# Modulated mixing block and convolutional gated FFN over eight cores

A Trainium2 kernel in raw Bass for eight cores, and a series of changes to it. Each change is traced through the code, then its result is given.

Each of eight cores processes 1024 tokens plus a halo, first through a token-mixing stage and then through a feed-forward stage whose hidden units are handled in four groups of eleven 128-row blocks. `Plan` records one instruction list per engine; signalled `P.op` calls and `P.dma` return (semaphore, count) tokens, and a consumer's `deps` become `wait_ge` instructions ahead of it in its own queue. Weights stream through three `RING` slots and a few side buffers, matmuls accumulate in PSUM banks 0 to 5, and ScalarE or VectorE empties those banks. The mixed residual is spilled to `outT` under the semaphore `st`, while `h2T` in `RC` feeds the up-projection and `yT` in `R1` collects the down-projection. The last group is finished in three column parts: squares are summed in banks 6 and 7, `yT` is scaled by the inverse root, and accumulating DMAs add it to the spilled residual.

## The inputs

The reference program's inputs, by name, type and shape, before any split over the cores:

~~~text
x: float32 [1, 8192, 2048]
c: float32 [1, 2048]
w_ada: float32 [1, 2048, 12288]
b_ada: float32 [1, 12288]
g_pre_mix: float32 [1, 2048]
g_post_mix: float32 [1, 2048]
w_in: float32 [1, 2048, 9216]
ln_v_g: float32 [1, 2048]
ln_v_b: float32 [1, 2048]
w_spatial: float32 [1, 8, 128, 128]
b_spatial: float32 [1, 8, 128]
w_pool: float32 [1, 4, 256, 256]
pool_scale: float32 [1, 1024]
w_branch_a: float32 [1, 2048, 2048]
w_branch_b: float32 [1, 1024, 2048]
w_out: float32 [1, 2048, 2048]
g_pre_ffn: float32 [1, 2048]
g_post_ffn: float32 [1, 2048]
w_up: float32 [1, 2048, 11264]
conv_w: float32 [1, 3, 11264]
conv_b: float32 [1, 11264]
w_down: float32 [1, 5632, 2048]
~~~

## The kernel

This version passes the check below. Parts that the changes do not touch are left out, as marked.

~~~python
import contextlib
import numpy as np
import concourse.bass as bass
import concourse.mybir as mybir
from concourse.bass_utils import run_bass_kernel_spmd
F32 = mybir.dt.float32
BF16 = mybir.dt.bfloat16
AF = mybir.ActivationFunctionType
ALU = mybir.AluOpType
AX = mybir.AxisListType
NCORE = 8
D = 2048
KC = 16
TOK = 1024
TM = 1152
NCH = 9
NE = 1026
FFN = 5632
NG = 4
GB = 11
EPS = 1e-6
POOL_WINDOWS = (2, 4, 8, 16)
V_GPM, V_GQM, V_GPF, V_GQF, V_PS, V_CW, V_CB, V_LG, V_LB = 0, 16, 32, 48, 64, 72, 336, 424, 440
NV = 456
UP_PCS = ((0, 512), (512, 512), (1024, 384))
def down_pcs(k):
    return ((0, 640), (640, 640), (1280, 640), (1920, 128)) if k == NG - 1 else ((0, 512), (512, 512), (1024, 512), (1536, 512))
def weight_layout():
    full = lambda ncols: [(0, KC, c, 512) for c in range(0, ncols, 512)]
    return {
# ... lines 31 to 34 left out
        "w_out": full(D),
        "w_up": [(0, KC, half * FFN + k * GB * 128 + c, n) for k in range(NG) for half in range(2) for (c, n) in UP_PCS],
        "w_down": [(k * GB, GB, c, n) for k in range(NG) for (c, n) in down_pcs(k)],
    }
def weight_offsets():
    out = {}
    for name, blocks in weight_layout().items():
        off = 0
        for b in blocks:
            out[(name,) + b] = off
            off += 128 * b[1] * b[3]
        out[name] = off
    return out
class Plan:
    ENGS = ("pe", "act", "dve", "pool", "sp")
    def __init__(self):
        self.q = {e: [] for e in self.ENGS}
        self.cnt = {e: 0 for e in self.ENGS}
        self.waited = {e: {} for e in self.ENGS}
        self.semnames = list(self.ENGS)
    def new_sem(self, name):
        self.cnt[name] = 0
        self.semnames.append(name)
        return name
    def _waits(self, eng, deps):
        for d in deps:
            if d is None:
                continue
            s, v = d
            if v <= 0 or self.waited[eng].get(s, 0) >= v:
                continue
            self.waited[eng][s] = v
            self.q[eng].append(("w", s, v))
    def op(self, eng, fn, deps=(), signal=True):
        self._waits(eng, deps)
        if signal:
            self.cnt[eng] += 1
            self.q[eng].append(("o", fn, eng, 1))
            return (eng, self.cnt[eng])
        self.q[eng].append(("o", fn, None, 0))
        return None
    def dma(self, eng, fn, sem, deps=()):
        self._waits(eng, deps)
        self.cnt[sem] += 16
        self.q[eng].append(("o", fn, sem, 16))
        return (sem, self.cnt[sem])
    def wait(self, eng, deps):
        self._waits(eng, deps)
    def emit(self, block, sems):
        def run(engname, e):
            for it in self.q[engname]:
                if it[0] == "w":
                    e.wait_ge(sems[it[1]], it[2])
                else:
                    ins = it[1](e)
                    if it[2] is not None:
                        ins.then_inc(sems[it[2]], it[3])
        if self.q["pe"]:
            block.tensor(lambda e: run("pe", e))
        if self.q["act"]:
            block.scalar(lambda e: run("act", e))
        if self.q["dve"]:
            block.vector(lambda e: run("dve", e))
        if self.q["pool"]:
            block.gpsimd(lambda e: run("pool", e))
        if self.q["sp"]:
            block.sync(lambda e: run("sp", e))
def build_program():
    nc = bass.Bass("TRN2", target_bir_lowering=False)
    def din(name, shape, dt=F32):
        return nc.dram_tensor(name, list(shape), dt, kind="ExternalInput").ap()
    xT = din("xT", [128, KC * TM])
    xP = din("xP", [3, 128, 16 * 342])
    c_col = din("c_col", [128, KC])
    b_ada_fm = din("b_ada_fm", [128, 96])
    vec_fm_d = din("vec_fm", [128, NV])
    bs_d = din("bs", [1, 1024])
    wsT_d = din("wsT", [128, 8 * 128])
    tri_d = din("tri", [128, 128])
    pcorr_d = din("pcorr", [128, 64])
    wpool_d = din("wpool", [128, 4 * 2 * 256])
    hmask_d = din("hmask", [128, 1])
    w_off = weight_offsets()
    w_dram = {name: din(name, [w_off[name]]) for name in weight_layout()}
    w_ada, w_in, w_ba, w_bb, w_out, w_up, w_down = ("w_ada", "w_in", "w_branch_a", "w_branch_b", "w_out", "w_up", "w_down")
    outT = nc.dram_tensor("outT", [D, TOK], F32, kind="ExternalOutput").ap()
    P = Plan()
    for s in ("ring0", "ring1", "ring2", "side0", "side1", "side2", "ld", "ldp", "ldc", "xin0", "xin1", "xin2", "xin3", "st", "fin", "xp0", "xp1", "xp2"):
        P.new_sem(s)
    with contextlib.ExitStack() as es:
        def sb(name, shape, dt):
            return es.enter_context(nc.sbuf_tensor(name, list(shape), dt))
        R1 = sb("R1", [128, 34848], BF16)
        RC = sb("RC", [128, 16800], BF16)
        RD = sb("RD", [128, 18432], BF16)
        RING = sb("RING", [128, 3 * 8192], BF16)
        SC = sb("SC", [128, 4104], F32)
        ps = es.enter_context(nc.psum_tensor("ps", [128, 4096], F32))
        def bview(reg, off_b, nbytes, dt):
            a = reg[:, off_b // 2:(off_b + nbytes) // 2]
            return a if dt == BF16 else a.bitcast(F32)
        def v3(ap2, k):
            return ap2.rearrange("p (k n) -> p k n", k=k)
        gu = v3(bview(R1, 0, 32832, BF16), 16)
        gv = v3(bview(R1, 32832, 36864, BF16), 9)
        yb = v3(bview(R1, 32832, 32832, BF16), 16)
        qT = v3(SC[:, :].bitcast(BF16), 8)
        part_f32 = [v3(bview(R1, i * 21888, 21888, F32), 16) for i in range(3)]
        yT = v3(bview(R1, 0, 65536, F32), 16)
        ya = bview(RC, 0, 32832, BF16).rearrange("p (t k n) -> p t k n", t=3, k=16)
        wpool = bview(RC, 25368, 4096, BF16).rearrange("p (g k e) -> p g k e", g=4, k=2)
        junk = [bview(RC, 29464 + i * 1024, 1024, BF16) for i in range(2)]
        WmT = v3(bview(RC, 0, 2048, BF16), 8)
        wsT_f = v3(bview(RC, 2048, 4096, F32), 8)
        tri = bview(RC, 6144, 512, F32)
        bs_bc = v3(bview(RC, 6656, 4096, F32), 8)
        rs_bc = v3(bview(RC, 10752, 4096, F32), 8)
        biasf = [bview(RC, 14848 + i * 512, 512, F32) for i in range(2)]
        hb = bview(RC, 15872, 128, F32)
        NACT = GB + 2
        act_home = [(RD, i * 2048) for i in range(10)] + [(R1, 65664), (RD, 20480), (RD, 22528)]
        actb = [bview(reg, off, 2048, BF16) for reg, off in act_home]
        hT = v3(bview(RD, 0, 36864, BF16), 16)
        h2T = ya
        ring = [v3(RING[:, i * 8192:(i + 1) * 8192], 16) for i in range(3)]
        ring_flat = [RING[:, i * 8192:(i + 1) * 8192] for i in range(3)]
        side_flat = {"mix": bview(RD, 0, 16384, BF16), "up": bview(RD, 20480, 16384, BF16), "down": bview(RD, NACT * 2048, 2816, BF16)}
        side_sem = {"mix": "side0", "up": "side1", "down": "side2"}
        mod_fm = sb("mod_fm", [128, 96], F32)
        bada = sb("bada", [128, 96], F32)
# ... lines 165 to 179 left out
        sems = {n: es.enter_context(nc.semaphore(n)) for n in P.semnames}
# ... lines 181 to 183 left out
        def _load(spec, side=None, deps=()):
            w_ap, r0, nk, c0, ncols = spec
            if side is None:
                s = ring_order.pop(0)
                flat, sem, deps = ring_flat[s][:, 0:nk * ncols], "ring%d" % s, ring_free[s] + list(deps)
                ring_free[s] = []
            else:
                s, flat, sem = None, side_flat[side][:, 0:nk * ncols], side_sem[side]
            dst = flat.rearrange("p (k n) -> p k n", k=nk)
            off = w_off[(w_ap, r0, nk, c0, ncols)]
            src = w_dram[w_ap][off:off + 128 * nk * ncols].rearrange("(p n) -> p n", p=128)
            tok = P.dma("pool", lambda e: e.dma_start(out=flat, in_=src, max_dma_last_dim=4096), sem, deps=deps)
            return s, dst, tok
        def load_piece(w_ap, r0, nk, c0, ncols, deps=()):
            return _load((w_ap, r0, nk, c0, ncols), deps=deps)
        def free_slot(s, tok):
            if s is None:
                return
            ring_free[s] = [tok]
            ring_order.append(s)
        bank_free = [[] for _ in range(8)]
        blk_next = [0]
        tm_next = [0]
        def bank(b):
            return ps[:, b * 512:(b + 1) * 512]
        def alloc_blk():
            i = blk_next[0] % 2
            blk_next[0] += 1
            deps = bank_free[3 * i] + bank_free[3 * i + 1] + bank_free[3 * i + 2]
            return i, deps
        def blk_view(i, n):
            return ps[:, 3 * i * 512:(3 * i + 3) * 512].rearrange("p (k n) -> p k n", k=3)[:, :, 0:n]
        def set_blk_free(i, toks):
            for b in range(3):
                bank_free[3 * i + b] = list(toks)
        def alloc_tm():
            b = tm_next[0] % 6
            tm_next[0] += 1
            return b, bank_free[b]
        def fm_block(lhsTs, rhs_fn, pieces, deps, kdeps=None):
            i, bdeps = alloc_blk()
            nk = len(lhsTs)
            tok = None
            first = True
            for kc in range(nk):
                for pi, (c0, n) in enumerate(pieces):
                    out_ap = bank(3 * i + pi)[:, 0:n]
                    last = (kc == nk - 1) and (pi == len(pieces) - 1)
                    tok = P.op("pe", lambda e, o=out_ap, l=lhsTs[kc], r=rhs_fn(kc, c0, n), st=(kc == 0), sp=(kc == nk - 1):
                               e.matmul(o, lhsT=l, rhs=r, start=st, stop=sp),
                               deps=((list(deps) + bdeps) if first else []) + ([kdeps[kc]] if (kdeps and pi == 0) else []), signal=last)
                    first = False
            mod_finish()
            return i, tok
        PCS_H = [(126, 342), (468, 342), (810, 342)]
        PCS_E = [(0, 342), (342, 342), (684, 342)]
        PCS_T = [(0, 512), (512, 512)]
        def all_ad():
            return [("act", P.cnt["act"]), ("dve", P.cnt["dve"]), ("pool", P.cnt["pool"])]
        xres = [bview(R1, kc * 4608, 4608, F32) for kc in range(15)] + [bview(RC, 0, 4608, F32)]
        t_xl = []
        for q in range(4):
            n = 4 if q < 3 else 3
            t_x = P.dma("sp", lambda e, q=q, n=n: e.dma_start(out=bview(R1, q * 18432, n * 4608, F32), in_=xT[:, q * 4 * TM:(q * 4 + n) * TM]), "xin%d" % q)
            if q == 3:
                t_x = P.dma("sp", lambda e: e.dma_start(out=xres[15], in_=xT[:, 15 * TM:16 * TM]), "xin3")
            t_xl += [t_x] * 4
            if q == 0:
                for dst, src in ((ccol[:], c_col), (bada[:], b_ada_fm), (vec[:], vec_fm_d), (hmask[:], hmask_d), (pcorr[:], pcorr_d)):
                    P.dma("sp", lambda e, dst=dst, src=src: e.dma_start(out=dst, in_=src[:, :]), "ldc")
        ldc_all = ("ldc", P.cnt["ldc"])
        t_ms = P.op("dve", lambda e: e.memset(epst[:], EPS))
        P.op("dve", lambda e: e.memset(ones_bf[:], 1.0 / D))
        P.op("dve", lambda e: e.memset(sel4[:], 0.0))
        for r in range(4):
            P.op("dve", lambda e, r=r: e.memset(sel4[32 * r:32 * r + 1, :], 1.0), deps=[("dve", P.cnt["dve"])])
        t_ones = P.op("dve", lambda e: e.memset(ps[:, 3584:4096], 0.0))
        P.op("dve", lambda e: e.memset(vsum[:], 0.0))
        t_vz = P.op("dve", lambda e: e.memset(vsq[:], 0.0))
        t_init = t_vz
        t_sc = P.op("act", lambda e: e.activation(out=scb[:], in_=ccol[:], func=AF.Silu), deps=[ldc_all, t_init])
        rstd0 = bview(RC, 4608, 4608, F32)
        sqb = [SC[:, i * 576:(i + 1) * 576].bitcast(BF16) for i in range(4)]
        mod_tok = [None] * 24
        mod_row_free = [None]
# ... lines 269 to 271 left out
        def mod_load(j, deps=()):
            return load_piece(w_ada, 0, KC, j * 512, 512, deps)
        def mod_mm(j, piece):
            s, wt, t_w = piece
            tok = None
            for kc in range(KC):
                r = kc % 4
                tok = P.op("pe", lambda e, kc=kc, wt=wt, r=r: e.matmul(ps[32 * r:32 * r + 1, 3584:4096], lhsT=scb[:, kc:kc + 1], rhs=wt[:, kc, :],
                                                                       start=(kc < 4), stop=(kc >= KC - 4)),
                           deps=[t_w, t_sc, t_ones, mod_row_free[0]] if kc == 0 else (), signal=(kc == KC - 1))
            free_slot(s, tok)
            t_hi = P.op("dve", lambda e: e.tensor_copy(out=modhl[0][:], in_=ps[:, 3584:4096]), deps=[tok, mod_hl_free[0]])
            t_lo = P.op("dve", lambda e: e.tensor_tensor(out=modhl[1][:], in0=ps[:, 3584:4096], in1=modhl[0][:], op=ALU.subtract), deps=[t_hi])
            mod_row_free[0] = t_lo
            def turn():
                tok = None
                for q in range(4):
                    for i in range(2):
                        tok = P.op("pe", lambda e, q=q, i=i: e.matmul(ps[:, 3072 + q:3072 + q + 1], lhsT=modhl[i][:, q * 128:(q + 1) * 128],
                                                                      rhs=sel4[:, 0:1], start=(i == 0), stop=(i == 1)),
                                   deps=[t_lo, t_ones, mod_col_free[0]] + bank_free[6] if q + i == 0 else (), signal=(q + i == 4))
# ... lines 293 to 300 left out
        def mod_piece(j, deps=()):
            mod_mm(j, mod_load(j, deps))
        def mod_finish():
            if mod_turn[0] is not None:
                t = mod_turn[0]
                mod_turn[0] = None
                t()
# ... lines 308 to 339 left out
        PCS_P = [(111, 347), (458, 347), (805, 347)]
        NP = 1041
# ... lines 342 to 350 left out
        q_ready = [None] * 8
        def p_mm(i, wt, t_w, bl, kcs, bdeps):
            tok = None
            for kc in kcs:
# ... lines 355 to 361 left out
        def p_evict(fb, i, tok):
            p_raw[fb] = P.op("act", lambda e: e.activation(out=v3(p_f[fb % 2], 3), in_=blk_view(i, 347), func=AF.Copy), deps=[tok, t_hp[15], t_xg[15]] + p_f_free[fb % 2])
            set_blk_free(i, [p_raw[fb]])
# ... lines 365 to 438 left out
        shift_quad(2, "both")
        def v_mm(b, c, wt, kcs, deps):
            tok = None
            for kc in kcs:
                tok = P.op("pe", lambda e, kc=kc: e.matmul(bank(b), lhsT=hT[:, kc, c * 128:(c + 1) * 128], rhs=wt[:, kc, :],
                                                          start=(kc == 0), stop=(kc == KC - 1)),
                           deps=[t_h[kc]] + (deps if kc == 0 else []), signal=(kc == KC - 1))
            return tok
# ... lines 447 to 449 left out
        def v_square():
            while vsq_q:
                c, g, t_v = vsq_q.pop(0)
                j = len(sq_toks) % 2
                gv_tok[c] = P.op("act", lambda e, c=c, g=g, j=j: e.activation(out=junk[j], in_=gv[:, c, g * 512:(g + 1) * 512], func=AF.Square,
                                                                         accum_out=vsq[:, c * 4 + g:c * 4 + g + 1]), deps=[t_v, q_dead, t_vz] + sq_toks[-2:-1])
                sq_toks.append(gv_tok[c])
        def v_evict(b, c, g, tok):
            t_v = P.op("act", lambda e: e.activation(out=gv[:, c, g * 512:(g + 1) * 512], in_=bank(b), func=AF.Gelu_apprx_tanh,
                                                     accum_out=vsum[:, c * 4 + g:c * 4 + g + 1]), deps=[tok, t_vz] + t_h)
            bank_free[b] = [t_v]
            v_square()
            vsq_q.append((c, g, t_v))
        ld_s3 = t_wm = t_rs = None
        mod_queue = list(range(8, 24))
        def maybe_mod(limit=20):
            if mod_queue and mod_queue[0] < limit:
                mod_piece(mod_queue.pop(0))
# ... lines 468 to 670 left out
        PN = 342
# ... lines 672 to 675 left out
        def sc_bufs(off, n, count, dt):
            size = n // 2 if dt == BF16 else n
            return [SC[:, off + i * size:off + (i + 1) * size].bitcast(BF16) if dt == BF16 else SC[:, off + i * size:off + (i + 1) * size]
                    for i in range(count)]
# ... lines 680 to 687 left out
        def alloc_mid():
            b = mid_next[0] % 4
            mid_next[0] += 1
            return b, bank_free[b]
# ... lines 692 to 699 left out
        def run_later(n):
            for _ in range(n):
                if later:
                    later.pop(0)()
        def load_x(t):
            for q in range(2):
                P.dma("sp", lambda e, q=q: e.dma_start(out=x_buf[:, q * 8:(q + 1) * 8, :].rearrange("p k n -> p (k n)"),
                                                       in_=xP[t, :, q * 8 * PN:(q + 1) * 8 * PN]),
                      "xp%d" % t, deps=x_free)
            x_tok[t] = ("xp%d" % t, P.cnt["xp%d" % t])
# ... lines 710 to 715 left out
            def root():
                state["s"] = P.op("act", lambda e: e.activation(out=rstd_m, in_=bank(6)[:, 0:PN], func=AF.Sqrt, bias=epst[:], scale=1.0),
                                  deps=[get_stat(), t_ggm] + rstd_m_free)
                bank_free[6] = [state["s"]]
            def invert():
                state["r"] = P.op("dve", lambda e: e.reciprocal(out=rstd_m, in_=rstd_m), deps=[state["s"]])
            def stat2(b, t_sq):
                def go():
                    tok = P.op("pe", lambda e: e.matmul(bank(7)[:, 0:PN], lhsT=ones_bf[:], rhs=h2T[:, t, b, :], start=(b == 0), stop=(b == KC - 1)),
                               deps=[t_sq] + (bank_free[7] if b == 0 else []))
                    state["tok"] = tok
                return go
            def chunk(b):
                t_a = P.op("dve", lambda e: e.scalar_tensor_tensor(out=m[:, b, :], in0=m[:, b, :], scalar=ggm[:, b:b + 1], in1=rstd_m,
                                                                   op0=ALU.mult, op1=ALU.mult), deps=[state["r"]])
                rstd_m_free[:] = [t_a]
                t_x = P.op("pool", lambda e: e.tensor_tensor(out=m[:, b, :], in0=m[:, b, :], in1=x_buf[:, b, :], op=ALU.add), deps=[t_a, x_tok[t]])
                xm_tok.append(t_x)
                squares.append((b, t_x))
            def square():
                for b, t_x in squares:
                    t_sq = P.op("act", lambda e, b=b: e.activation(out=h2T[:, t, b, :], in_=m[:, b, :], func=AF.Square), deps=[t_x, part_pe[t]])
                    pending.append(stat2(b, t_sq))
                del squares[:]
            def spill(q):
                lo = 2 if t == 0 else 0
                return P.dma("sp", lambda e: e.dma_start(out=outT[q * 512:(q + 1) * 512, t * PN + lo - 2:(t + 1) * PN - 2].rearrange("(k p) n -> p k n", p=128),
                                                         in_=m[:, q * 4:(q + 1) * 4, lo:PN]), "st", deps=[xm_tok[-1]])
            def pair(b):
                def go():
                    square()
                    chunk(b)
                    chunk(b + 1)
                    if b % 4 == 2:
                        spill_tok[t] = spill(b // 4)
                    if b == KC - 2:
                        x_free[:] = [xm_tok[-1]]
                        if t < 2:
                            load_x(t + 1)
                    while len(pending) > lag:
                        pending.pop(0)()
                return go
            def drain():
                square()
                for g in pending[:2]:
                    g()
                del pending[:2]
            def root2():
                state["s2"] = P.op("act", lambda e: e.activation(out=rstd_x, in_=bank(7)[:, 0:PN], func=AF.Sqrt, bias=epst[:], scale=1.0),
                                   deps=[state["tok"], t_gsf] + rstd_x_free)
                bank_free[7] = [state["s2"]]
            def invert2():
                state["r2"] = P.op("dve", lambda e: e.reciprocal(out=rstd_x, in_=rstd_x), deps=[state["s2"]])
            def norm(b0):
                def go():
                    for b in range(b0, b0 + 4):
                        f = b % 4
                        t_a = P.op("dve", lambda e, b=b, f=f: e.scalar_tensor_tensor(out=tf[f], in0=m[:, b, :], scalar=gsf[:, b:b + 1], in1=rstd_x,
                                                                                     op0=ALU.mult, op1=ALU.mult), deps=[state["r2"]] + tf_free[f])
                        t_h = P.op("act", lambda e, b=b, f=f: e.activation(out=h2T[:, t, b, :], in_=tf[f], func=AF.Identity,
                                                                           bias=mod_fm[:, 48 + b:49 + b], scale=1.0), deps=[t_a, mod_tok[15], part_pe[t]])
                        tf_free[f] = [t_h]
                        rstd_x_free[:] = [t_a]
                    if b0 == KC - 4:
                        if t == 0:
                            t_h = P.op("dve", lambda e: e.tensor_scalar(out=h2T[:, 0, :, 0:2], in0=h2T[:, 0, :, 0:2], scalar1=hmask[:, 0:1], scalar2=None, op0=ALU.mult),
                                       deps=[t_h, ldc_all])
                        h2_tok[t] = t_h
                        part_free[0 if t != 1 else 2] = [t_a, spill_tok[t]]
# ... lines 785 to 795 left out
        for t in range(3):
# ... lines 797 to 799 left out
            for blk in range(KC):
# ... lines 801 to 816 left out
                def stat(blk=blk, q=q, t_sq=t_sq):
                    tk = P.op("pe", lambda e: e.matmul(bank(6)[:, 0:PN], lhsT=ones_bf[:], rhs=sqm[q], start=(blk == 0), stop=(blk == KC - 1)),
                              deps=[t_sq] + (bank_free[6] if blk == 0 else []))
                    sqm_free[q] = [tk]
                    return tk
# ... lines 822 to 824 left out
                run_later(2 if blk in (0, KC - 1) else 1)
                if t == 2 and bl == 3 and blk < 12:
                    free_slot(s, tok)
            part_pe[t] = tok
# ... lines 829 to 832 left out
        def ffn_up_specs(k, half):
            col_base = half * FFN + k * GB * 128
            return [("w_up", 0, KC, col_base + pc0, pn) for (pc0, pn) in UP_PCS]
        down_last = {}
        up_first_dead = None
        act_ready = {}
        def act_slot(k, m):
            return actb[(k * GB + m) % NACT]
        def act_deps(k, m):
            if k == 0:
                return [mix_dead]
            d = down_last.get(k - 1 if m >= 2 else k - 2)
            return [d if d is not None else up_first_dead]
        def conv(half, k, m, raw, cbuf, t_raw, cb_free_toks, c0, n, between=None):
            mg = k * GB + m
            cwc = V_CW + (half * 44 + mg) * 3
            cbc = V_CB + half * 44 + mg
            dst = act_slot(k, m)[:, c0:c0 + n]
            t_c0 = P.op("act", lambda e: e.activation(out=cbuf, in_=raw[:, 2:n + 2], func=AF.Identity, bias=vec[:, cbc:cbc + 1], scale=vec[:, cwc + 2:cwc + 3]),
                        deps=[t_raw, ldc_all] + cb_free_toks)
            if between is not None:
                between()
            t_c1 = P.op("dve", lambda e: e.scalar_tensor_tensor(out=cbuf, in0=raw[:, 1:n + 1], scalar=vec[:, cwc + 1:cwc + 2], in1=cbuf,
                                                                op0=ALU.mult, op1=ALU.add), deps=[t_c0])
            t_c2 = P.op("dve", lambda e: e.scalar_tensor_tensor(out=cbuf, in0=raw[:, 0:n], scalar=vec[:, cwc:cwc + 1], in1=cbuf,
                                                                op0=ALU.mult, op1=ALU.add), deps=[t_c1])
            if half == 0:
                t_o = P.op("act", lambda e: e.activation(out=dst, in_=cbuf, func=AF.Gelu_apprx_tanh), deps=[t_c2] + act_deps(k, m))
            else:
                t_o = P.op("dve", lambda e: e.tensor_tensor(out=dst, in0=dst, in1=cbuf, op=ALU.mult), deps=[t_c2] + act_ready[(k, m)])
            return t_c2, t_o
        up0 = [up_first] + [load_piece(*sp_) for sp_ in ffn_up_specs(0, 0)[1:] + ffn_up_specs(0, 1)[:1]]
# ... lines 865 to 868 left out
        NAB = 2 * PN
        rawAB = [bview(R1, 43776 + i * 2736, 2736, F32) for i in range(2)]
        cbAB = [bview(R1, 43776 + 5472 + i * 2728, 2728, F32) for i in range(2)]
        rawC = [bview(R1, 43776 + 10928 + i * 1376, 1376, F32) for i in range(2)]
        cbC = [bview(R1, 43776 + 13680 + i * 1368, 1368, F32) for i in range(2)]
        ctail = bview(R1, 43776 + 16416, 8 * len(up0_blocks), F32).rearrange("p (m n) -> p m n", n=2)
        raw_free = [[], []]
        cbf = [[], []]
        tail_tok = []
        def up0_mm(x, t, deps):
            (s, wt, t_w), bl, _, _, _ = up0_blocks[x]
            b = 2 * (x % 2) + t
            tok = None
            for kc in range(KC):
                tok = P.op("pe", lambda e, kc=kc: e.matmul(bank(b)[:, 0:PN], lhsT=wt[:, kc, bl * 128:(bl + 1) * 128], rhs=h2T[:, t, kc, :],
                                                          start=(kc == 0), stop=(kc == KC - 1)),
                           deps=[t_w, h2_tok[t]] + deps if kc == 0 else (), signal=(kc == KC - 1))
            return tok
        def up0_both(x, deps):
# ... lines 888 to 890 left out
            for kc in range(KC):
                for t in range(2):
                    tok = P.op("pe", lambda e, t=t, kc=kc: e.matmul(bank(b0 + t)[:, 0:PN], lhsT=wt[:, kc, bl * 128:(bl + 1) * 128], rhs=h2T[:, t, kc, :],
                                                                   start=(kc == 0), stop=(kc == KC - 1)),
                               deps=[t_w] + deps if kc + t == 0 else (), signal=(kc == KC - 1 and t == 1))
            return tok
        for x, (_, _, _, half, m) in enumerate(up0_blocks):
# ... lines 898 to 908 left out
            b = x % 2
            t_st = P.op("act", lambda e, b0=b0, b=b: e.activation(out=v3(rawAB[b], 2), in_=v3(ps[:, b0 * 512:(b0 + 2) * 512], 2)[:, :, 0:PN], func=AF.Copy),
                        deps=[tok] + raw_free[b] + part_free[2])
            bank_free[b0] = [t_st]
            bank_free[b0 + 1] = [t_st]
            tail_tok.append(P.op("dve", lambda e, b=b, x=x: e.tensor_copy(out=ctail[:, x, :], in_=rawAB[b][:, NAB - 2:NAB]), deps=[t_st] + part_free[2]))
            t_c2, t_o = conv(half, 0, m, rawAB[b], cbAB[b], t_st, cbf[b], 0, NAB - 2, between=lambda: run_later(1))
            raw_free[b] = [t_c2]
            cbf[b] = [t_o]
            act_ready.setdefault((0, m), []).append(t_o)
        while later:
            run_later(1)
# ... lines 921 to 924 left out
        for x, ((s, wt, t_w), bl, last, half, m) in enumerate(up0_blocks):
            bk, bdeps = alloc_mid()
            for kc in range(KC):
                tok = P.op("pe", lambda e, bk=bk, kc=kc, wt=wt, bl=bl: e.matmul(bank(bk)[:, 0:PN], lhsT=wt[:, kc, bl * 128:(bl + 1) * 128],
                                                                               rhs=h2T[:, 2, kc, :], start=(kc == 0), stop=(kc == KC - 1)),
                           deps=[t_w, h2_tok[2]] + bdeps if kc == 0 else (), signal=(kc == KC - 1))
            b = x % 2
            t_hd = P.op("dve", lambda e, b=b, x=x: e.tensor_copy(out=rawC[b][:, 0:2], in_=ctail[:, x, :]), deps=[tail_tok[x]] + raw_free[b])
            t_st = P.op("act", lambda e, bk=bk, b=b: e.activation(out=rawC[b][:, 2:PN + 2], in_=bank(bk)[:, 0:PN], func=AF.Copy),
                        deps=[tok, t_hd] + raw_free[b])
            bank_free[bk] = [t_st]
            t_c2, t_o = conv(half, 0, m, rawC[b], cbC[b], t_st, cbf[b], NAB - 2, PN)
            raw_free[b] = [t_c2]
            cbf[b] = [t_o]
            act_ready[(0, m)].append(t_o)
            if last:
                free_slot(s, tok)
                if x == 3:
                    up_first_dead = tok
        spill_all = ("st", P.cnt["st"])
        first_done = all_ad()
        stg = [SC[:, i * 1026:(i + 1) * 1026] for i in range(2)]
        cb = [SC[:, 2052 + i * 1024:2052 + (i + 1) * 1024] for i in range(2)]
        stg_free = [list(first_done), list(first_done)]
        cb_free = [list(first_done), list(first_done)]
        nblk = [0]
        def up_block(k, half, m, wt, t_w, bl):
            i, tok = fm_block([wt[:, kc, bl * 128:(bl + 1) * 128] for kc in range(KC)],
                              lambda kc, c0, n: h2T[:, c0 // PN, kc, :], PCS_E, [t_w])
            b = nblk[0] % 2
            nblk[0] += 1
            t_st = P.op("act", lambda e: e.activation(out=v3(stg[b], 3), in_=blk_view(i, PN), func=AF.Copy), deps=[tok] + stg_free[b])
            set_blk_free(i, [t_st])
            t_c2, t_o = conv(half, k, m, stg[b], cb[b], t_st, cb_free[b], 0, TOK)
            stg_free[b] = [t_c2]
            cb_free[b] = [t_o]
            act_ready[(k, m)] = [t_o]
            return tok
        y_ready = [None] * KC
        held = None
        for k in range(NG):
            for half in (0, 1):
                if k == 0 and half == 0:
                    continue
                m = 0
                for p, sp_ in enumerate(ffn_up_specs(k, half)):
                    if k == 0 and p == 0:
                        m = 4
                        continue
                    if held is not None:
                        s, wt, t_w = held
                        held = None
                        bl0 = 1
                        m = 1
                    else:
                        s, wt, t_w = load_piece(*sp_)
                        bl0 = 0
                    for bl in range(bl0, sp_[4] // 128):
                        tok = up_block(k, half, m, wt, t_w, bl)
                        m += 1
                    free_slot(s, tok)
                    if mod_queue and p == (1 if k == 0 else 0):
                        mod_piece(mod_queue.pop(0))
            if k < NG - 1:
                held = load_piece(*ffn_up_specs(k + 1, 0)[0])
                up_block(k + 1, 0, 0, held[1], held[2], 0)
                for q, (c0, n) in enumerate(down_pcs(k)):
                    s, wt, t_w = load_piece("w_down", k * GB, GB, c0, n)
                    for ob in range(n // 128):
                        o = c0 // 128 + ob
                        i, tok = fm_block([wt[:, kc, ob * 128:(ob + 1) * 128] for kc in range(GB)],
                                          lambda kc, c0, n, k=k: act_slot(k, kc)[:, c0:c0 + n], PCS_T, [t_w],
                                          kdeps=[act_ready[(k, kc)][-1] for kc in range(GB)])
                        src = ps[:, 3 * i * 512:(3 * i + 2) * 512]
                        if k == 0:
                            if o % 2:
                                t_y = P.op("dve", lambda e, o=o, src=src: e.tensor_copy(out=yT[:, o, :], in_=src), deps=[tok, spill_all] + first_done)
                            else:
                                t_y = P.op("act", lambda e, o=o, src=src: e.activation(out=yT[:, o, :], in_=src, func=AF.Copy), deps=[tok, spill_all] + first_done)
                        else:
                            t_y = P.op("dve", lambda e, o=o, src=src: e.tensor_tensor(out=yT[:, o, :], in0=src, in1=yT[:, o, :], op=ALU.add),
                                       deps=[tok, y_ready[o]])
                        set_blk_free(i, [t_y])
                        y_ready[o] = t_y
                    free_slot(s, tok)
                down_last[k] = tok
        k = NG - 1
        t_ggf = P.op("dve", lambda e: e.tensor_tensor(out=ggf, in0=mod_fm[:, 80:96], in1=vec[:, V_GQF:V_GQF + 16], op=ALU.mult),
                     deps=[mod_tok[23], ldc_all])
        wd = []
        for j, (c0, n) in enumerate(down_pcs(k)):
            spec = ("w_down", k * GB, GB, c0, n)
            wd.append(load_piece(*spec) if j < 3 else _load(spec, "down", [mix_dead]))
        up_done = all_ad()
        sqy = [SC[:, i * 256:(i + 1) * 256].bitcast(BF16) for i in range(4)]
        sqy_free = [list(up_done) for _ in range(4)]
        rstd_y = [SC[:, 1024:1536], SC[:, 1536:1792], SC[:, 1792:2048]]
        fin_q = []
        P.op("act", lambda e: e.activation(out=rstd_y[0][:, 0:1], in_=epst[:], func=AF.Sqrt), deps=up_done)
        def finish_part(j, c0, n, t_stat):
            t_s = P.op("act", lambda e: e.activation(out=rstd_y[j][:, 0:n], in_=bank(6 + j % 2)[:, 0:n], func=AF.Sqrt, bias=epst[:], scale=1.0),
                       deps=[t_stat, t_ggf] + up_done)
            bank_free[6 + j % 2] = [t_s]
            t_r = []
            def invert():
                t_r.append(P.op("dve", lambda e: e.reciprocal(out=rstd_y[j][:, 0:n], in_=rstd_y[j][:, 0:n]), deps=[t_s]))
            def one(o):
                def go():
                    t_a = P.op("dve", lambda e: e.scalar_tensor_tensor(out=yT[:, o, c0:c0 + n], in0=yT[:, o, c0:c0 + n], scalar=ggf[:, o:o + 1],
                                                                       in1=rstd_y[j][:, 0:n], op0=ALU.mult, op1=ALU.mult), deps=t_r)
                    if o % 4 == 3:
                        P.dma("pool", lambda e: e.dma_start(out=outT[(o - 3) * 128:(o + 1) * 128, c0:c0 + n].rearrange("(k p) n -> p k n", p=128),
                                                            in_=yT[:, o - 3:o + 1, c0:c0 + n], accum_op=ALU.add), "fin", deps=[t_a, spill_all])
                return go
            fin_q.append(lambda: None)
            fin_q.append(invert)
            for o in range(KC):
                fin_q.append(one(o))
        parts = ((0, 512), (512, 256), (768, 256))
        stat_q = []
        nsq = [0]
        for j, (c0, n) in enumerate(parts):
            for o in range(KC):
                pc = min(o // 5, 3)
                s, wt, t_w = wd[pc]
                ob = o - 5 * pc
                bk, bdeps = alloc_tm()
                for kc in range(GB):
                    tok = P.op("pe", lambda e, bk=bk, kc=kc, wt=wt, ob=ob, c0=c0, n=n: e.matmul(bank(bk)[:, 0:n], lhsT=wt[:, kc, ob * 128:(ob + 1) * 128],
                                                                                                rhs=act_slot(NG - 1, kc)[:, c0:c0 + n], start=(kc == 0), stop=(kc == GB - 1)),
                               deps=([t_w] + bdeps if kc == 0 else []) + act_ready[(k, kc)], signal=(kc == GB - 1))
                t_y = P.op("dve", lambda e, o=o, bk=bk, c0=c0, n=n: e.tensor_tensor(out=yT[:, o, c0:c0 + n], in0=bank(bk)[:, 0:n], in1=yT[:, o, c0:c0 + n], op=ALU.add),
                           deps=[tok, y_ready[o]])
                bank_free[bk] = [t_y]
                q = nsq[0] % 4
                nsq[0] += 1
                t_sq = P.op("act", lambda e, o=o, q=q, c0=c0, n=n: e.activation(out=sqy[q][:, 0:n], in_=yT[:, o, c0:c0 + n], func=AF.Square),
                            deps=[t_y] + sqy_free[q])
                def stat(j=j, c0=c0, n=n, o=o, q=q, t_sq=t_sq):
                    tk = P.op("pe", lambda e: e.matmul(bank(6 + j % 2)[:, 0:n], lhsT=ones_bf[:], rhs=sqy[q][:, 0:n], start=(o == 0), stop=(o == KC - 1)),
                              deps=[t_sq] + (bank_free[6 + j % 2] if o == 0 else []))
                    sqy_free[q] = [tk]
                    if o == KC - 1:
                        finish_part(j, c0, n, tk)
                stat_q.append(stat)
                if len(stat_q) > 2:
                    stat_q.pop(0)()
                for _ in range(2 if o >= 11 else 1):
                    if fin_q:
                        fin_q.pop(0)()
        while stat_q:
            stat_q.pop(0)()
        while fin_q:
            fin_q.pop(0)()
        P.wait("sp", [("fin", P.cnt["fin"])])
        P.emit(block, sems)
    return nc
_NC_CACHE = {}
def _pool_corr(first_core):
    r = np.ones((4, 16), np.float32)
    if first_core:
        for gi, win in enumerate(POOL_WINDOWS):
            for t in range(16):
                r[gi, t] = win / min(t + 1, win)
    return np.ascontiguousarray(np.broadcast_to(r.reshape(1, 64), (128, 64)))
def kernel(x, c, w_ada, b_ada, g_pre_mix, g_post_mix, w_in, ln_v_g, ln_v_b, w_spatial, b_spatial,
           w_pool, pool_scale, w_branch_a, w_branch_b, w_out, g_pre_ffn, g_post_ffn, w_up, conv_w,
           conv_b, w_down):
    f = np.float32
    x = np.asarray(x, f)
    S = x.shape[1]
    assert S == NCORE * TOK
    def fm(v, nblk):
        return np.asarray(v, f).reshape(nblk, 128).T
    xs = x[0]
    xpad = np.concatenate([np.zeros((128, D), f), xs], axis=0)
    vec_fm = np.concatenate([
        fm(g_pre_mix[0], 16), fm(g_post_mix[0], 16), fm(g_pre_ffn[0], 16), fm(g_post_ffn[0], 16),
        fm(pool_scale[0], 8),
        np.asarray(conv_w[0], f).T.reshape(88, 128, 3).transpose(1, 0, 2).reshape(128, 264),
        fm(conv_b[0], 88), fm(ln_v_g[0], 16), fm(ln_v_b[0], 16)], axis=1)
    vec_fm = np.ascontiguousarray(vec_fm, f)
    assert vec_fm.shape == (128, NV)
    common = {
        "c_col": np.ascontiguousarray(fm(c[0], 16)),
        "b_ada_fm": np.ascontiguousarray(fm(b_ada[0], 96)),
        "vec_fm": vec_fm,
        "bs": np.ascontiguousarray(np.asarray(b_spatial[0], f).reshape(1, 1024)),
        "wsT": np.ascontiguousarray(np.asarray(w_spatial[0], f).transpose(2, 0, 1).reshape(128, 1024)),
        "tri": np.ascontiguousarray(np.triu(np.ones((128, 128), f))),
        "wpool": np.ascontiguousarray(np.asarray(w_pool[0], f).reshape(4, 2, 128, 256).transpose(2, 0, 1, 3).reshape(128, 2048)),
    }
    weights = {"w_ada": w_ada, "w_in": w_in, "w_branch_a": w_branch_a, "w_branch_b": w_branch_b, "w_out": w_out, "w_up": w_up, "w_down": w_down}
    for name, blocks in weight_layout().items():
        w = np.asarray(weights[name][0], f)
        common[name] = np.concatenate([
            w[r0 * 128:(r0 + nk) * 128, c0:c0 + n].reshape(nk, 128, n).transpose(1, 0, 2).reshape(-1)
            for (r0, nk, c0, n) in blocks])
    in_maps = []
    for core in range(NCORE):
# ... lines 1125 to 1129 left out
        m["hmask"] = np.full((128, 1), 0.0 if core == 0 else 1.0, f)
        in_maps.append(m)
    if "nc" not in _NC_CACHE:
        _NC_CACHE["nc"] = build_program()
    res = run_bass_kernel_spmd(_NC_CACHE["nc"], in_maps, core_ids=list(range(NCORE)))
    outs = [np.asarray(r["outT"], f) for r in res.results]
    full = np.concatenate(outs, axis=1).T
    return np.ascontiguousarray(full[None], f)
~~~

## The check

Each version is built for the chip and then run in the instruction-level simulator with its race detector on. The run must end, and the outputs must be finite and agree with the reference within bounds. A version can fail by a data race (a PSUM bank conflict among them), a semaphore race, a deadlock, NaN or inf, wrong values, a read of memory that it has not written, or a refusal by the build. The simulator fills memory that was never written with NaN and refuses most reads of bytes that still belong to an earlier tile.

## Change 1, to the kernel above

This one passes the check and is taken as given; some later changes start from it.

~~~diff
--- before.py
+++ after.py
@@ -119,7 +119,7 @@
     w_ada, w_in, w_ba, w_bb, w_out, w_up, w_down = ("w_ada", "w_in", "w_branch_a", "w_branch_b", "w_out", "w_up", "w_down")
     outT = nc.dram_tensor("outT", [D, TOK], F32, kind="ExternalOutput").ap()
     P = Plan()
-    for s in ("ring0", "ring1", "ring2", "side0", "side1", "side2", "ld", "ldp", "ldc", "xin0", "xin1", "xin2", "xin3", "st", "fin", "xp0", "xp1", "xp2"):
+    for s in ("ring0", "ring1", "ring2", "side0", "side1", "side2", "ld", "ldp", "ldc", "xin0", "xin1", "xin2", "xin3", "st", "fin", "fin2", "xm", "xp0", "xp1", "xp2"):
         P.new_sem(s)
     with contextlib.ExitStack() as es:
         def sb(name, shape, dt):
~~~

## Change 2, on top of change 1

~~~diff
--- before.py
+++ after.py
@@ -983,6 +983,7 @@
                         tok = up_block(k, half, m, wt, t_w, bl)
                         m += 1
                     free_slot(s, tok)
+                    up_last = tok
                     if mod_queue and p == (1 if k == 0 else 0):
                         mod_piece(mod_queue.pop(0))
             if k < NG - 1:
@@ -1016,9 +1017,13 @@
             spec = ("w_down", k * GB, GB, c0, n)
             wd.append(load_piece(*spec) if j < 3 else _load(spec, "down", [mix_dead]))
         up_done = all_ad()
+        xm = v3(bview(RC, 0, 32768, F32), 16)
+        for q in range(4):
+            t_xm = P.dma("sp", lambda e, q=q: e.dma_start(out=xm[:, q * 4:(q + 1) * 4, :], in_=outT[q * 512:(q + 1) * 512, 512:1024].rearrange("(k p) n -> p k n", p=128)),
+                         "xm", deps=[spill_all, up_last])
         sqy = [SC[:, i * 256:(i + 1) * 256].bitcast(BF16) for i in range(4)]
         sqy_free = [list(up_done) for _ in range(4)]
-        rstd_y = [SC[:, 1024:1536], SC[:, 1536:1792], SC[:, 1792:2048]]
+        rstd_y = [SC[:, 1024:1536], bank(7)[:, 256:512], bank(6)[:, 256:512]]
         fin_q = []
         P.op("act", lambda e: e.activation(out=rstd_y[0][:, 0:1], in_=epst[:], func=AF.Sqrt), deps=up_done)
         def finish_part(j, c0, n, t_stat):
@@ -1026,13 +1031,21 @@
                        deps=[t_stat, t_ggf] + up_done)
             bank_free[6 + j % 2] = [t_s]
             t_r = []
+            t_out = [None, None]
             def invert():
                 t_r.append(P.op("dve", lambda e: e.reciprocal(out=rstd_y[j][:, 0:n], in_=rstd_y[j][:, 0:n]), deps=[t_s]))
             def one(o):
                 def go():
                     t_a = P.op("dve", lambda e: e.scalar_tensor_tensor(out=yT[:, o, c0:c0 + n], in0=yT[:, o, c0:c0 + n], scalar=ggf[:, o:o + 1],
                                                                        in1=rstd_y[j][:, 0:n], op0=ALU.mult, op1=ALU.mult), deps=t_r)
-                    if o % 4 == 3:
+                    if j > 0:
+                        k_ = 1 if o % 3 == 1 else 0
+                        t_out[k_] = P.op("dve" if k_ else "pool", lambda e: e.tensor_tensor(out=yT[:, o, c0:c0 + n], in0=yT[:, o, c0:c0 + n],
+                                                                                           in1=xm[:, o, c0 - 512:c0 - 512 + n], op=ALU.add), deps=[t_a, t_xm])
+                        if o % 4 == 3:
+                            P.dma("sp", lambda e: e.dma_start(out=outT[(o - 3) * 128:(o + 1) * 128, c0:c0 + n].rearrange("(k p) n -> p k n", p=128),
+                                                              in_=yT[:, o - 3:o + 1, c0:c0 + n]), "fin2", deps=t_out)
+                    elif o % 4 == 3:
                         P.dma("pool", lambda e: e.dma_start(out=outT[(o - 3) * 128:(o + 1) * 128, c0:c0 + n].rearrange("(k p) n -> p k n", p=128),
                                                             in_=yT[:, o - 3:o + 1, c0:c0 + n], accum_op=ALU.add), "fin", deps=[t_a, spill_all])
                 return go
@@ -1043,16 +1056,31 @@
         parts = ((0, 512), (512, 256), (768, 256))
         stat_q = []
         nsq = [0]
+        AHEAD = 3
+        ahead = []
+        def last_mm(j, o, kcs, bk, bdeps):
+            c0, n = parts[j]
+            pc = min(o // 5, 3)
+            s, wt, t_w = wd[pc]
+            ob = o - 5 * pc
+            tok = None
+            for kc in kcs:
+                tok = P.op("pe", lambda e, kc=kc: e.matmul(bank(bk)[:, 0:n], lhsT=wt[:, kc, ob * 128:(ob + 1) * 128],
+                                                          rhs=act_slot(NG - 1, kc)[:, c0:c0 + n], start=(kc == 0), stop=(kc == GB - 1)),
+                           deps=([t_w] + bdeps if kc == 0 else []) + act_ready[(k, kc)], signal=(kc == GB - 1))
+            return tok
         for j, (c0, n) in enumerate(parts):
             for o in range(KC):
-                pc = min(o // 5, 3)
-                s, wt, t_w = wd[pc]
-                ob = o - 5 * pc
-                bk, bdeps = alloc_tm()
-                for kc in range(GB):
-                    tok = P.op("pe", lambda e, bk=bk, kc=kc, wt=wt, ob=ob, c0=c0, n=n: e.matmul(bank(bk)[:, 0:n], lhsT=wt[:, kc, ob * 128:(ob + 1) * 128],
-                                                                                                rhs=act_slot(NG - 1, kc)[:, c0:c0 + n], start=(kc == 0), stop=(kc == GB - 1)),
-                               deps=([t_w] + bdeps if kc == 0 else []) + act_ready[(k, kc)], signal=(kc == GB - 1))
+                if j == 0 and o == 0:
+                    for o_ in range(AHEAD):
+                        ahead.append(alloc_tm())
+                        last_mm(0, o_, range(GB - 1), *ahead[-1])
+                if j == 0 and o < AHEAD:
+                    bk = ahead[o][0]
+                    tok = last_mm(j, o, [GB - 1], bk, [])
+                else:
+                    bk, bdeps = alloc_tm()
+                    tok = last_mm(j, o, range(GB), bk, bdeps)
                 t_y = P.op("dve", lambda e, o=o, bk=bk, c0=c0, n=n: e.tensor_tensor(out=yT[:, o, c0:c0 + n], in0=bank(bk)[:, 0:n], in1=yT[:, o, c0:c0 + n], op=ALU.add),
                            deps=[tok, y_ready[o]])
                 bank_free[bk] = [t_y]
~~~

The change preloads half of the spilled residual into `xm`, adds it on-chip before plain `fin2` stores, moves two `rstd_y` buffers into PSUM, and starts three output blocks' matmuls early. Two things are to be checked: whether the `xm` load into `RC` follows the last read of `h2T`, and whether the program's end is held until every `fin2` store has landed.

`xm` covers bytes 0 to 32767 of `RC`, inside the 32832 bytes of `h2T` (`h2T = ya`). The last readers there are the matmuls of `up_block`. `up_last = tok` is rewritten after every piece and ends as the signalled final matmul of `k` = 3, `half` = 1, third piece. Matmuls complete in program order, so SP's wait on `deps=[spill_all, up_last]` puts the load behind every read of `h2T`. This place holds.

For `j` = 1 and 2, `go()` starts an SP store at `o` = 3, 7, 11 and 15. That makes eight stores of 16 increments each, so `fin2` ends at 128. The token that `P.dma` returns for them is dropped.

The closing line is `P.wait("sp", [("fin", P.cnt["fin"])])`. `fin` is raised only by the four accumulating Pool DMAs of `j` = 0, so SP waits for 64 on another semaphore. SP has issued the stores by then, but the DMA page of the Trainium skill takes only the full completion count as landed data. The program can end while columns 512 to 1023 of `outT` are still being written.

Verdict: it fails with a semaphore race.

Result: the version failed with a semaphore race.

~~~text
SemaphoreRace: The program ends on core 0 but no engine of the core is ordered after these semaphore increments. Wait for each on core 0 before the program ends (a plain Pool drain also waits for Pool's own DMAs):
  semaphore $120 fin2: SP (I-16321) (incremented it to 16), SP (I-16324) (incremented it to 32), SP (I-16327) (incremented it to 48), 4 more, and last SP (I-16342) (incremented it to 128)
~~~

## Change 3, on top of change 1

~~~diff
--- before.py
+++ after.py
@@ -983,6 +983,7 @@
                         tok = up_block(k, half, m, wt, t_w, bl)
                         m += 1
                     free_slot(s, tok)
+                    up_last = tok
                     if mod_queue and p == (1 if k == 0 else 0):
                         mod_piece(mod_queue.pop(0))
             if k < NG - 1:
@@ -1016,9 +1017,13 @@
             spec = ("w_down", k * GB, GB, c0, n)
             wd.append(load_piece(*spec) if j < 3 else _load(spec, "down", [mix_dead]))
         up_done = all_ad()
+        xm = v3(bview(RC, 0, 32768, F32), 16)
+        for q in range(4):
+            t_xm = P.dma("sp", lambda e, q=q: e.dma_start(out=xm[:, q * 4:(q + 1) * 4, :], in_=outT[q * 512:(q + 1) * 512, 512:1024].rearrange("(k p) n -> p k n", p=128)),
+                         "xm", deps=[spill_all, up_last])
         sqy = [SC[:, i * 256:(i + 1) * 256].bitcast(BF16) for i in range(4)]
         sqy_free = [list(up_done) for _ in range(4)]
-        rstd_y = [SC[:, 1024:1536], SC[:, 1536:1792], SC[:, 1792:2048]]
+        rstd_y = [SC[:, 1024:1536], bank(7)[:, 256:512], bank(6)[:, 256:512]]
         fin_q = []
         P.op("act", lambda e: e.activation(out=rstd_y[0][:, 0:1], in_=epst[:], func=AF.Sqrt), deps=up_done)
         def finish_part(j, c0, n, t_stat):
@@ -1026,13 +1031,21 @@
                        deps=[t_stat, t_ggf] + up_done)
             bank_free[6 + j % 2] = [t_s]
             t_r = []
+            t_out = [None, None]
             def invert():
                 t_r.append(P.op("dve", lambda e: e.reciprocal(out=rstd_y[j][:, 0:n], in_=rstd_y[j][:, 0:n]), deps=[t_s]))
             def one(o):
                 def go():
                     t_a = P.op("dve", lambda e: e.scalar_tensor_tensor(out=yT[:, o, c0:c0 + n], in0=yT[:, o, c0:c0 + n], scalar=ggf[:, o:o + 1],
                                                                        in1=rstd_y[j][:, 0:n], op0=ALU.mult, op1=ALU.mult), deps=t_r)
-                    if o % 4 == 3:
+                    if j > 0:
+                        k_ = 1 if o % 3 == 1 else 0
+                        t_out[k_] = P.op("dve" if k_ else "pool", lambda e: e.tensor_tensor(out=yT[:, o, c0:c0 + n], in0=yT[:, o, c0:c0 + n],
+                                                                                           in1=xm[:, o, c0 - 512:c0 - 512 + n], op=ALU.add), deps=[t_a, t_xm])
+                        if o % 4 == 3:
+                            P.dma("sp", lambda e: e.dma_start(out=outT[(o - 3) * 128:(o + 1) * 128, c0:c0 + n].rearrange("(k p) n -> p k n", p=128),
+                                                              in_=yT[:, o - 3:o + 1, c0:c0 + n]), "fin2", deps=t_out)
+                    elif o % 4 == 3:
                         P.dma("pool", lambda e: e.dma_start(out=outT[(o - 3) * 128:(o + 1) * 128, c0:c0 + n].rearrange("(k p) n -> p k n", p=128),
                                                             in_=yT[:, o - 3:o + 1, c0:c0 + n], accum_op=ALU.add), "fin", deps=[t_a, spill_all])
                 return go
@@ -1076,7 +1089,7 @@
             stat_q.pop(0)()
         while fin_q:
             fin_q.pop(0)()
-        P.wait("sp", [("fin", P.cnt["fin"])])
+        P.wait("sp", [("fin", P.cnt["fin"]), ("fin2", P.cnt["fin2"])])
         P.emit(block, sems)
     return nc
 _NC_CACHE = {}
~~~

The change loads the residual's last 512 columns into `xm`, adds them on Pool and DVE, stores through `fin2` with a final wait, and moves two `rstd_y` buffers into PSUM. Two things are to be checked: whether the `xm` load follows all spills and the last read of `h2T` in `RC`, and whether `t_out` covers all four adds behind each `fin2` store.

`spill_all = ("st", P.cnt["st"])` is the whole `st` count, taken after `while later:` has drained, and the printed code after it starts no spill. Each `xm` load carries `deps=[spill_all, up_last]`. The 32768 bytes of `xm` lie over `h2T` in `RC`, and `up_last` ends as the final matmul of the last `up_block`. The TensorE page of the Trainium skill has matmuls complete in program order, so spills and reads of `h2T` both precede the load.

With `k_ = 1 if o % 3 == 1 else 0`, DVE adds `o` = 1, 4, 7, 10 and 13, and Pool adds the rest. Each group of four ends with a fresh token in both entries of `t_out`: 3 and 1, 6 and 7, 11 and 10, 15 and 13. Both queues are FIFO, so the two waits cover all four adds.

Every add waits for `t_xm`, count 64 from four loads, so no store overwrites residual still unread. The eight stores raise `fin2` to 128, and SP's closing wait names that count. The PSUM halves of `rstd_y` are written after the last `stat` matmul into their bank, since bank 7 serves `j` = 1 alone and bank 6 serves `j` = 2 last.

Verdict: it passes the check.

Result: the version passed the check.

## Change 4, on top of change 3

~~~diff
--- before.py
+++ after.py
@@ -1056,16 +1056,31 @@
         parts = ((0, 512), (512, 256), (768, 256))
         stat_q = []
         nsq = [0]
+        AHEAD = 3
+        ahead = []
+        def last_mm(j, o, kcs, bk, bdeps):
+            c0, n = parts[j]
+            pc = min(o // 5, 3)
+            s, wt, t_w = wd[pc]
+            ob = o - 5 * pc
+            tok = None
+            for kc in kcs:
+                tok = P.op("pe", lambda e, kc=kc: e.matmul(bank(bk)[:, 0:n], lhsT=wt[:, kc, ob * 128:(ob + 1) * 128],
+                                                          rhs=act_slot(NG - 1, kc)[:, c0:c0 + n], start=(kc == 0), stop=(kc == GB - 1)),
+                           deps=([t_w] + bdeps if kc == 0 else []) + act_ready[(k, kc)], signal=(kc == GB - 1))
+            return tok
         for j, (c0, n) in enumerate(parts):
             for o in range(KC):
-                pc = min(o // 5, 3)
-                s, wt, t_w = wd[pc]
-                ob = o - 5 * pc
-                bk, bdeps = alloc_tm()
-                for kc in range(GB):
-                    tok = P.op("pe", lambda e, bk=bk, kc=kc, wt=wt, ob=ob, c0=c0, n=n: e.matmul(bank(bk)[:, 0:n], lhsT=wt[:, kc, ob * 128:(ob + 1) * 128],
-                                                                                                rhs=act_slot(NG - 1, kc)[:, c0:c0 + n], start=(kc == 0), stop=(kc == GB - 1)),
-                               deps=([t_w] + bdeps if kc == 0 else []) + act_ready[(k, kc)], signal=(kc == GB - 1))
+                if j == 0 and o == 0:
+                    for o_ in range(AHEAD):
+                        ahead.append(alloc_tm())
+                        last_mm(0, o_, range(GB - 1), *ahead[-1])
+                if j == 0 and o < AHEAD:
+                    bk = ahead[o][0]
+                    tok = last_mm(j, o, [GB - 1], bk, [])
+                else:
+                    bk, bdeps = alloc_tm()
+                    tok = last_mm(j, o, range(GB), bk, bdeps)
                 t_y = P.op("dve", lambda e, o=o, bk=bk, c0=c0, n=n: e.tensor_tensor(out=yT[:, o, c0:c0 + n], in0=bank(bk)[:, 0:n], in1=yT[:, o, c0:c0 + n], op=ALU.add),
                            deps=[tok, y_ready[o]])
                 bank_free[bk] = [t_y]
~~~

The change moves the last down-projection's matmuls into `last_mm` and issues all but the final contraction step of the first three blocks ahead of those final steps. Two things are to be checked: whether each split accumulation keeps its PSUM bank to itself until its final matmul is evicted, and whether every matmul still waits for its weights, its bank and its `act_ready` tokens.

`alloc_tm()` counts modulo six, so the three calls in the `AHEAD` loop return three different banks out of 0 to 5. The calls for `o` = 3, 4 and 5 take the other three. `o` = 6 is the first to receive the bank of `o` = 0, and by then `bank_free[bk] = [t_y]` names the DVE add that reads that finished sum. In between, `stat` writes only bank 6, and the PSUM `rstd_y` halves lie in banks 6 and 7. `start=(kc == 0)` clears only its own bank, so step 10 adds to steps 0 to 9 and nobody else enters the bank before eviction.

Step 0 of each block carries `[t_w] + bdeps`, with `bdeps` unpacked from `ahead[-1]`. The closing call passes `[]` and has `kc` = 10, so it repeats neither. Both waits already stand earlier in PE's own queue, and matmuls start in program order. `act_ready[(k, kc)]` is appended at every step, including `kc` = 10. That step alone signals, so `tok` stands for the complete eleven-step sum that `t_y` waits for.

Verdict: it passes the check.

Result: the version passed the check.
